# A change to a kernel

A Trainium2 kernel in Tile. Each change is traced through the code before it is run; then its result is given, and at the end why.

## The inputs

From the reference program:

~~~python
D_MODEL = 2048
BATCH = 1
SEQ = 512
DEPTH = 1
DEC_BATCH = 8
DEC_SEQ = 8
PAST_LEN = 2048
PAGE_SIZE = 128
N_HEADS = 32
N_KV_HEADS = 8
HEAD_DIM = 64
Q_PER_KV = N_HEADS // N_KV_HEADS
ATTN_WIDTH = N_HEADS * HEAD_DIM
KV_WIDTH = N_KV_HEADS * HEAD_DIM
WINDOW = 128
SSM_EXPAND = 2
SSM_WIDTH = SSM_EXPAND * D_MODEL
SSM_HEAD_DIM = 64
SSM_HEADS = SSM_WIDTH // SSM_HEAD_DIM
SSM_GROUPS = 8
HEADS_PER_GROUP = SSM_HEADS // SSM_GROUPS
D_STATE = 128
CONV_W = 4
CONV_DIM = SSM_WIDTH + 2 * SSM_GROUPS * D_STATE
SSD_CHUNK = 128
NORM_EPS = 1e-6
IN_SIZES = (ATTN_WIDTH, KV_WIDTH, KV_WIDTH, ATTN_WIDTH, CONV_DIM, SSM_WIDTH, SSM_HEADS, D_MODEL, D_MODEL)
IN_DIM = sum(IN_SIZES)
kernel_name = "hybrid_swa_sink_alibi_mamba2_gated_merge_step"
_drawn_inputs = setup_inputs
def setup_inputs(seed: int = 0) -> dict:
    key = jax.random.key(seed)
    ks = jax.random.split(key, 20)
    f32 = jnp.float32
    nrm = lambda k, shape, s=1.0: jax.random.normal(k, shape, f32) * s
    dt0 = jnp.exp(jax.random.uniform(ks[10], (DEPTH, SSM_HEADS), f32, math.log(1e-3), math.log(1e-1)))
    return {
        "x_prompt": nrm(ks[0], (BATCH, SEQ, D_MODEL)),
        "x_sample": nrm(ks[1], (DEC_BATCH, DEC_SEQ, D_MODEL)),
        "cache_k": nrm(ks[2], (DEPTH, DEC_BATCH, WINDOW, N_KV_HEADS, HEAD_DIM)),
        "cache_v": nrm(ks[3], (DEPTH, DEC_BATCH, WINDOW, N_KV_HEADS, HEAD_DIM)),
        "state_ssm": nrm(ks[4], (DEPTH, DEC_BATCH, SSM_HEADS, SSM_HEAD_DIM, D_STATE), 0.5),
        "state_conv": nrm(ks[5], (DEPTH, DEC_BATCH, CONV_W - 1, CONV_DIM)),
        "norm_pre": 1.0 + nrm(ks[6], (DEPTH, D_MODEL), 0.05),
        "w_in": nrm(ks[7], (DEPTH, D_MODEL, IN_DIM), D_MODEL ** -0.5),
        "conv_w": nrm(ks[8], (DEPTH, CONV_W, CONV_DIM), CONV_W ** -0.5),
        "conv_b": nrm(ks[9], (DEPTH, CONV_DIM), 0.05),
        "dt_bias": dt0 + jnp.log(-jnp.expm1(-dt0)),
        "a_log": jnp.log(jax.random.uniform(ks[11], (DEPTH, SSM_HEADS), f32, 1.0, 16.0)),
        "d_skip": 1.0 + nrm(ks[12], (DEPTH, SSM_HEADS), 0.1),
        "ssm_norm": 1.0 + nrm(ks[13], (DEPTH, SSM_WIDTH), 0.05),
        "attn_sinks": nrm(ks[14], (DEPTH, N_HEADS), 0.5),
        "w_attn_br": nrm(ks[15], (DEPTH, ATTN_WIDTH, D_MODEL), ATTN_WIDTH ** -0.5),
        "w_ssm_br": nrm(ks[16], (DEPTH, SSM_WIDTH, D_MODEL), SSM_WIDTH ** -0.5),
        "w_out": nrm(ks[17], (DEPTH, D_MODEL, D_MODEL), D_MODEL ** -0.5),
        "norm_post": 1.0 + nrm(ks[18], (DEPTH, D_MODEL), 0.05),
    }
def setup_inputs(seed=0):
    import zlib
    import numpy as np
    out = dict(_drawn_inputs(seed))
    spreads = {}
    factors = {'attn_sinks': 5.843}
    for name, (base, spread) in spreads.items():
        noise = np.random.default_rng([zlib.crc32(name.encode()), seed]).standard_normal(out[name].shape)
        drawn = base * np.exp(spread * noise) if base else spread * noise
        out[name] = __import__('jax').numpy.asarray(drawn.astype(out[name].dtype))
    for name, factor in factors.items():
        out[name] = (out[name] * factor).astype(out[name].dtype)
    return out
~~~

## The kernel

This version passes the check below. Parts that the changes do not touch are left out, as marked.

~~~python
from collections import deque
from contextlib import ExitStack
import numpy as np
import concourse.bacc as bacc
import concourse.bass as bass
import concourse.tile as tile
from concourse import mybir
from concourse.bass_utils import run_bass_kernel_spmd
F32 = mybir.dt.float32
F32R = mybir.dt.float32r
AF = mybir.ActivationFunctionType
ALU = mybir.AluOpType
PSUM = bass.MemoryType.PSUM
DRAM = bass.MemoryType.DRAM
P = 128
D = 2048
KC = 16
TP = 512
TS = 64
T = TP + TS
TH = T // 2
NB = 8
HD = 64
NKV = 8
GQ = 4
NH = 32
SH = 64
SG = 8
NCONV = 48
UK = 8
EPS = 1e-6
FAR = 1e30
Z_A, Z_S, G_A, G_S, KK, VV, QQ, XBC = 0, 16, 48, 64, 80, 84, 88, 104
N_IN = 152
SLOPES = [float(np.exp2(np.float32(-8.0 * (h + 1) / NH))) for h in range(NH)]
C_ID, C_TRI, C_BDT, C_BDO, C_BM, C_II = 0, 128, 256, 320, 384, 388
C_END = 516
A_DP, A_DS, A_SL = 0, 256, 800
A_END = 808
P_NPRE, P_CW, P_CB, P_SN, P_NPOST, P_DS = 0, 16, 208, 256, 288, 304
P_DTB, P_AL, P_SK, P_SKR = 336, 400, 464, 496
P_END = 504
def constants():
# ... lines 44 to 55 left out
    d = i[:, None] + P - np.arange(2 * P)[None, :]
    a[:, A_DP : A_DP + 2 * P] = np.where((d >= 0) & (d < P), d, FAR)
    b_r, g_r, q_r = i // 32, (i // 8) % 4, i % 8
    kb, ks = np.arange(512) // P, np.arange(512) % P
# ... lines 60 to 63 left out
    d2 = np.where((nb[None, :] == b_r[:, None]) & (d2 >= 0), d2, FAR)
    a[:, A_DS : A_DS + 544] = np.concatenate([d1, d2], axis=1)
    for j in range(NKV):
        a[:, A_SL + j] = [-SLOPES[GQ * j + g] for g in g_r]
    return c, a
def rr(gens):
    gens = list(gens)
    while gens:
        for g in list(gens):
            try:
                next(g)
            except StopIteration:
                gens.remove(g)
                continue
            yield
class Prog:
    def __init__(self, tc, io):
        self.tc, self.nc, self.io = tc, tc.nc, io
        self.bg = deque()
        self.rate = 0.0
        self.credit = 0.0
        self.n = 0
        self.plan, self.tiles, self.di, self.si, self.ui = [], {}, 0, 0, 0
    def nm(self, s):
        self.n += 1
        return f"{s}_{self.n}"
    def t(self, pool, shape, tag, dt=F32, bufs=None):
        kw = {} if bufs is None else {"bufs": bufs}
        return pool.tile(list(shape), dt, tag=tag, name=self.nm(tag), **kw)
    def ps(self):
        return self.t(self.pp, (P, 512), "pb", bufs=4)
    def ld(self, out, src):
        self.nc.sync.dma_start(out, src)
    def st(self, dst, src):
        self.nc.sync.dma_start(dst, src)
    def pump(self):
        self.credit += self.rate
        while self.credit >= 1.0 and self.bg:
            self.credit -= 1.0
            self.step()
    def step(self):
        try:
            next(self.bg[0])
        except StopIteration:
            self.bg.popleft()
    def drain(self):
        while self.bg:
            self.step()
        self.credit = 0.0
    def w_dma(self, upto):
        while self.di < min(upto + 1, len(self.plan)):
            raw = self.t(self.wp, (P, UK * P), "wr", bufs=3)
            self.ld(raw, self.plan[self.di])
            self.tiles[self.di] = raw
            self.di += 1
    def w_split(self, upto):
        nc = self.nc
        while self.si < min(upto + 1, len(self.plan)):
            self.w_dma(self.si)
            raw = self.tiles[self.si]
            wh = self.t(self.wp, (P, UK * P), "wh", F32R, bufs=2)
            wl = self.t(self.wp, (P, UK * P), "wl", F32R, bufs=2)
            nc.scalar.copy(wh, raw)
            nc.vector.tensor_sub(wl, raw, wh.bitcast(F32))
            self.tiles[self.si] = (wh, wl)
            self.si += 1
    def dense(self, evac, m=P):
        nc = self.nc
        ps = self.t(self.pp, (P, 2, 512), "pd", bufs=2)
        k = 0
        while k < KC:
            u = self.ui
            self.ui += 1
            self.w_split(u)
            self.w_dma(u + 2)
            wh, wl = self.tiles.pop(u)
            for kk in range(UK * P // m):
                a = wh[:, kk * m : kk * m + m]
                b = wl[:, kk * m : kk * m + m]
                first, last = k == 0, k == KC - 1
                for wt, xt, s in ((a, self.XH, 0), (a, self.XL, 1), (b, self.XH, 2)):
                    for h in range(2):
                        nc.tensor.matmul(
                            ps[0:m, h, :TH],
                            wt,
                            xt[k][:, h * TH : h * TH + TH],
                            start=first and s == 0,
                            stop=last and s == 2,
                        )
                k += 1
                if kk == 1:
                    self.w_split(u + 1)
                    self.w_dma(u + 3)
                self.pump()
        evac(ps[0:m, :, :TH])
    def operand(self, k, src, scale=None):
        nc = self.nc
        xh = self.t(self.xp, (P, T), f"xh{k}", F32R)
        xl = self.t(self.xp, (P, T), f"xl{k}", F32R)
        if scale is None:
            nc.scalar.copy(xh, src)
            nc.vector.tensor_sub(xl, src, xh.bitcast(F32))
        else:
            nc.scalar.activation(xh, src, AF.Identity, scale=scale)
            nc.vector.scalar_tensor_tensor(xl, src, scale, xh.bitcast(F32), ALU.mult, ALU.subtract)
        self.XH[k], self.XL[k] = xh, xl
    def rstd(self, pool, sq, n, dst):
# ... lines 171 to 179 left out
        rp = self.t(pool, (P, 5), "rs_p", bufs=2)
        nc.gpsimd.tensor_tensor(rp, r, self.mhalf[:, 0:5], ALU.pow)
        b1 = self.ps()
        for i in range(4):
            nc.tensor.matmul(
                b1[:, i * P : i * P + P], rp[:, i : i + 1].broadcast_to([P, P]), self.ident, start=True, stop=True
            )
        b2 = self.ps()
        nc.tensor.matmul(
            b2[:, 0:TS], rp[0:TS, 4:5].broadcast_to([TS, P]), self.ident[0:TS, 0:TS], start=True, stop=True
        )
        nc.scalar.copy(dst[:, 0:TP], b1)
        nc.scalar.copy(dst[:, TP:T], b2[:, 0:TS])
    def run(self):
# ... lines 194 to 209 left out
        with ExitStack() as es:
            self.cp = es.enter_context(tc.tile_pool(name="cp", bufs=1))
            self.wp = es.enter_context(tc.tile_pool(name="wp", bufs=2))
            self.xp = es.enter_context(tc.tile_pool(name="xp", bufs=1))
            self.rp = es.enter_context(tc.tile_pool(name="rp", bufs=2))
            self.pp = es.enter_context(tc.tile_pool(name="pp", bufs=2, space=PSUM))
            self.dp = es.enter_context(tc.tile_pool(name="dp", bufs=1, space=DRAM))
# ... lines 217 to 232 left out
            dt = lambda n, s: self.dp.tile(list(s), F32, tag=n, name=n)
# ... lines 234 to 251 left out
    def setup(self, s2, cst):
        nc, io = self.nc, self.io
        p2 = s2.enter_context(self.tc.tile_pool(name="p2", bufs=2))
        self.p2 = p2
        accs = [None, None]
        for k in range(KC):
# ... lines 258 to 271 left out
            else:
                sq = self.t(p2, (P, T), "sq", bufs=4)
                nc.scalar.activation(sq, xr, AF.Square)
                (nc.vector if h else nc.gpsimd).tensor_add(accs[h], accs[h], sq)
        nc.vector.tensor_add(accs[0], accs[0], accs[1])
        self.acc0 = accs[0]
    def rs_evac(self, ps, dst):
        m = ps.shape[0]
        self.nc.vector.tensor_tensor(dst.rearrange("p (a b) -> p a b", a=2), ps, self.RSv[0:m], ALU.mult)
    def dt_evac(self, pd):
# ... lines 282 to 294 left out
        nc.vector.scalar_tensor_tensor(e, x, -1.0, x, ALU.mult, ALU.max)
        nc.scalar.activation(e, e, AF.Exp, scale=-1.0)
        d = self.t(p, (P, 5, SH), "dd", bufs=1)
        nc.vector.tensor_scalar(d, e, 2.0, None, ALU.add)
# ... lines 299 to 311 left out
        ea = self.t(p, (P, SH), "ea", bufs=1)
        nc.scalar.activation(ea, par[:, P_AL : P_AL + SH], AF.Exp)
        adt = self.t(p, (P, 5, SH), "adt", bufs=1)
        nc.vector.scalar_tensor_tensor(
            adt, self.dt, -1.0, ea.unsqueeze(1).broadcast_to([P, 5, SH]), ALU.mult, ALU.mult
        )
        self.adt = adt
    def dt_tail(self):
# ... lines 320 to 325 left out
        nc.tensor.matmul(last[0:TS, 4 * SH : 5 * SH], self.bdo, adt[0:TS, 4], start=True, stop=True)
        at = self.at = self.t(self.cp, (P, 5, SH), "at")
        nc.vector.memset(at, 0.0)
        atf = at.rearrange("p c h -> p (c h)")
        nc.vector.tensor_copy(atf[:, 0 : 4 * SH], cum[:, 0 : 4 * SH])
        nc.vector.tensor_copy(atf[0:TS, 4 * SH :], cum[0:TS, 4 * SH : 5 * SH])
# ... lines 332 to 335 left out
        nc.vector.tensor_sub(decf[0:TS, 4 * SH :], last[0:TS, 4 * SH : 5 * SH], atf[0:TS, 4 * SH :])
        nc.scalar.activation(dec, dec, AF.Exp)
        self.ep = self.t(self.cp, (P, 4 * SH), "ep")
        nc.scalar.activation(self.ep, last[:, 0 : 4 * SH], AF.Exp)
        yield
        es_ps = self.ps()
        for b in range(NB):
            nc.tensor.matmul(
                es_ps[:, b * SH : b * SH + SH],
                self.bdo[:, 8 * b : 8 * b + 1].broadcast_to([TS, P]),
                adt[0:TS, 4],
                start=True,
                stop=True,
            )
        self.es = self.t(self.cp, (P, NB, SH), "es")
        nc.scalar.activation(self.es.rearrange("p b h -> p (b h)"), es_ps, AF.Exp)
        tr, tr2 = self.ps(), self.ps()
        for i in range(4):
            nc.tensor.transpose(tr[0:SH, i * P : i * P + P], at[:, i], self.ident)
        nc.tensor.transpose(tr2[0:SH, 0:TS], at[0:TS, 4], self.ident[0:TS, 0:TS])
        att = self.t(p, (SH, T), "att", bufs=1)
        nc.scalar.copy(att[:, 0:TP], tr[0:SH])
# ... lines 358 to 360 left out
        for h in range(2):
            nc.tensor.matmul(t2[64 * h : 64 * h + 64, 0:SH], self.ident[0:TS, 0:TS], at[0:TS, 4], start=True, stop=True)
        self.eat = self.t(self.cp, (P, SH), "eat")
        nc.scalar.activation(self.eat, t2[:, 0:SH], AF.Exp)
        self.st(self.d_at, att)
        yield
    def stage2(self, s2):
# ... lines 368 to 371 left out
        L = 3 + TP + 11 * NB
        n = L - 3
        def silu_to(dst):
            def f(ps):
                raw = self.t(self.rp, (P, T), "raw", bufs=2)
                self.rs_evac(ps, raw)
                nc.scalar.activation(raw, raw, AF.Silu)
                self.st(dst, raw)
            return f
        def conv_to(m):
            def f(ps):
                s = self.t(p, (P, L), "cs", bufs=3)
                nc.gpsimd.memset(s[:, 0:3], 0.0)
                sv = s[:, 3 + TP : L].rearrange("p (b w) -> p b w", b=NB)
                nc.gpsimd.tensor_copy(
                    sv[:, :, 0:3], scv[:, m * 24 : m * 24 + 24].rearrange("p (b w) -> p b w", b=NB)
                )
# ... lines 389 to 394 left out
                )
                nc.gpsimd.tensor_copy(cvo[:, m, 0:3], s[:, TP : TP + 3])
                nc.gpsimd.tensor_copy(cvo[:, m, 3:27].rearrange("p (b w) -> p b w", b=NB), sv[:, :, 8:11])
                acc = self.t(p, (P, n), "cacc", bufs=2)
                cw = lambda w: par[:, P_CW + 4 * m + w : P_CW + 4 * m + w + 1]
                nc.scalar.activation(acc, s[:, 0:n], AF.Identity, bias=par[:, P_CB + m : P_CB + m + 1], scale=cw(0))
                for w in range(1, 4):
                    nc.vector.scalar_tensor_tensor(acc, s[:, w : w + n], cw(w), acc, ALU.mult, ALU.add)
# ... lines 403 to 409 left out
        def f0(ps):
            self.rstd(self.cp, self.acc0, float(D), self.RS)
            first(ps)
# ... lines 413 to 415 left out
        self.ld(scv, io["scv"])
        self.rate = 0.2
        for c in range(2, 16):
            if c == 3:
                self.bg.append(self.dt_tail())
            self.dense(silu_to(self.d_za[c]))
        self.drain()
        self.rate = 0.0
        for c in range(32):
            self.dense(silu_to(self.d_zs[c]))
# ... lines 426 to 428 left out
    def stage3(self, s3):
        nc, io = self.nc, self.io
        p = self.p3 = s3.enter_context(self.tc.tile_pool(name="p3", bufs=2))
        self.ac = self.t(p, (P, A_END), "ac", bufs=1)
        self.ld(self.ac, io["acst"])
        for i, (src, dst) in enumerate((("ck_nat", "o_ksc"), ("cv_nat", "o_vsc"))):
            for b in range(NB):
                self.st(io[dst][b], io[src][b, 8:])
        self.rate = 0.72
        KV = {}
        QJ = {}
        def k_evac(jj):
            def f(ps):
                raw = self.t(self.rp, (P, T), "raw", bufs=2)
                self.rs_evac(ps, raw)
                self.st(io["o_k"][jj], raw[:, 384:T])
                for h in range(2):
                    kh = self.t(p, (P, T), "kh", F32R, bufs=3)
                    kl = self.t(p, (P, T), "kl", F32R, bufs=3)
                    s, o = slice(64 * h, 64 * h + 64), slice(64 - 64 * h, 128 - 64 * h)
                    nc.scalar.copy(kh[s], raw[s])
                    nc.vector.tensor_sub(kl[s], raw[s], kh[s].bitcast(F32))
                    nc.scalar.copy(kh[o], raw[s])
                    nc.vector.tensor_sub(kl[o], raw[s], kh[s].bitcast(F32))
                    KV[2 * jj + h] = [kh, kl]
            return f
        def v_evac(jj):
            def f(ps):
                raw = self.t(self.rp, (P, T), "raw", bufs=2)
                self.rs_evac(ps, raw)
                self.st(io["o_v"][jj], raw[:, 384:T])
                self.vraw = raw
            return f
        def v_tail(jj):
            raw = self.vraw
            tr, tn = self.ps(), self.ps()
            for i in range(4):
                nc.tensor.transpose(tr[:, i * P : i * P + P], raw[:, i * P : i * P + P], self.ident)
            for u in range(2):
                nc.tensor.transpose(tn[0:32, u * P : u * P + P], raw[:, TP + 32 * u : TP + 32 * u + 32], self.ident)
            vh = self.t(p, (P, 4, P), "vh", F32R, bufs=2)
            vl = self.t(p, (P, 4, P), "vl", F32R, bufs=2)
            trv = tr.rearrange("p (c n) -> p c n", c=4)
            nc.scalar.copy(vh, trv)
            nc.vector.tensor_sub(vl, trv, vh.bitcast(F32))
            vn = self.t(p, (32, 2, P), "vn", bufs=2)
            nc.scalar.copy(vn.rearrange("p c n -> p (c n)"), tn[0:32, 0 : 2 * P])
            for h in range(2):
                KV[2 * jj + h] += [vh, vl, vn]
        def q_evac(j, c):
            def f(ps):
                raw = self.t(self.rp, (P, T), "raw", bufs=2)
                self.rs_evac(ps, raw)
                if c == 0:
                    QJ[j] = ([], self.t(p, (P, 2, 4, GQ, 8), "q2s", F32R, bufs=2))
                for h in range(2):
                    g = 2 * c + h
                    q2 = self.t(p, (P, TP), "q2", F32R, bufs=6)
                    s, o = slice(64 * h, 64 * h + 64), slice(64 - 64 * h, 128 - 64 * h)
                    nc.scalar.activation(q2[s], raw[s, 0:TP], AF.Copy, scale=0.125)
                    nc.vector.scalar_tensor_tensor(
                        q2[o], raw[s, 0:TP], 0.125, q2[s].bitcast(F32), ALU.mult, ALU.subtract
                    )
                    rs = raw[s, TP:T].rearrange("p (u b w) -> p u b w", u=2, b=4)
                    qs = QJ[j][1][:, :, :, g, :]
                    nc.scalar.activation(qs[s], rs, AF.Copy, scale=0.125)
                    nc.vector.scalar_tensor_tensor(qs[o], rs, 0.125, qs[s].bitcast(F32), ALU.mult, ALU.subtract)
                    QJ[j][0].append(q2)
            return f
        ready = [0]
        def master():
            prev = None
            for j in range(NKV):
                while ready[0] <= j:
                    yield
                bias = self.t(p, (P, GQ, 2 * P), "bias", bufs=1)
                for g in range(GQ):
                    nc.gpsimd.tensor_scalar(
                        bias[:, g], self.ac[:, A_DP : A_DP + 2 * P], -SLOPES[GQ * j + g], None, ALU.mult
                    )
                bs = self.t(p, (P, 544), "bs", bufs=1)
                nc.gpsimd.tensor_scalar(
                    bs, self.ac[:, A_DS : A_DS + 544], self.ac[:, A_SL + j : A_SL + j + 1], None, ALU.mult
                )
                for i in range(6):
                    st = {}
                    if i < 4:
                        f, b = self.a_front(j, i, bias, KV[j], QJ[j], st), self.a_back(j, i, KV[j], st)
                    else:
                        f, b = self.s_front(j, i - 4, bs, KV[j], QJ[j], st), self.s_back(j, i - 4, KV[j], st)
                    yield from rr([f] if prev is None else [f, prev])
                    prev = b
            yield from prev
        self.bg.append(master())
        for jj in range(4):
            self.dense(k_evac(jj))
            self.dense(v_evac(jj))
            for h in range(2):
                j = 2 * jj + h
                for c in range(2):
                    self.dense(q_evac(j, c))
                    if h == 0 and c == 0:
                        v_tail(jj)
                ready[0] = j + 1
        for c in range(2):
            self.dense(self.g_evac(self.d_ga[c]))
        self.drain()
    def g_evac(self, dst):
        def f(ps):
            raw = self.t(self.rp, (P, T), "raw", bufs=2)
            self.rs_evac(ps, raw)
            self.st(dst, raw)
        return f
    def za_load(self, j, c0, n, st):
        za = self.t(self.p3, (64, GQ, P), "za", bufs=3)
        src = self.d_za[2 * j : 2 * j + 2].rearrange("c (h p) t -> p (c h) t", p=64)
        self.ld(za[:, :, 0:n], src[:, :, c0 : c0 + n])
        st["za"] = za
    def za_store(self, j, c0, n, st):
        dst = self.d_a[2 * j : 2 * j + 2].rearrange("c (h p) t -> p (c h) t", p=64)
        self.st(dst[:, :, c0 : c0 + n], st["za"][:, :, 0:n])
    def a_front(self, j, i, bias, kv, q, st):
        nc, p = self.nc, self.p3
        KH, KL = kv[0], kv[1]
        sk = self.par[:, P_SK + GQ * j : P_SK + GQ * j + GQ]
        nk = P if i == 0 else 2 * P
        k0 = max(0, (i - 1) * P)
        sm = self.t(p, (P, 4, GQ), "sm4", bufs=3)
        S = st["S"] = self.t(p, (P, GQ, 2 * P), "s", bufs=2)
        for pr in range(2):
            ps = self.ps()
            for g2 in range(2):
                pv = ps[:, g2 * 2 * P : g2 * 2 * P + nk]
                w = q[0][2 * pr + g2][:, i * P : i * P + P]
                nc.tensor.matmul(pv, w, KH[:, k0 : k0 + nk], start=True, stop=False)
                nc.tensor.matmul(pv, w, KL[:, k0 : k0 + nk], start=False, stop=True)
            for g2 in range(2):
                g = 2 * pr + g2
                nc.vector.tensor_tensor_reduce(
                    S[:, g, 0:nk],
                    ps[:, g2 * 2 * P : g2 * 2 * P + nk],
                    bias[:, g, 2 * P - nk : 2 * P],
                    1.0,
                    sk[:, g : g + 1],
                    ALU.add,
                    ALU.max,
                    sm[:, 0, g : g + 1],
                )
            if pr == 0:
                yield
        nc.vector.tensor_scalar(sm[:, 1], sm[:, 0], -1.0, None, ALU.mult)
        nc.vector.tensor_add(sm[:, 2], sk, sm[:, 1])
        for g in range(GQ):
            s = S[:, g, 0:nk]
            nc.scalar.activation(s, s, AF.Exp, bias=sm[:, 1, g : g + 1], accum_out=sm[:, 3, g : g + 1])
        nc.scalar.activation(sm[:, 2], sm[:, 2], AF.Exp)
        self.za_load(j, i * P, P, st)
        yield
        nc.vector.tensor_add(sm[:, 3], sm[:, 3], sm[:, 2])
        nc.vector.reciprocal(sm[:, 2], sm[:, 3])
        for g in range(GQ):
            s = S[:, g, 0:nk]
            nc.gpsimd.tensor_scalar(s, s, sm[:, 2, g : g + 1], None, ALU.mult)
        yield
    def a_back(self, j, i, kv, st):
        nc, p = self.nc, self.p3
        vh, vl = kv[2], kv[3]
        vs = slice(64 * (j % 2), 64 * (j % 2) + 64)
        kb = 1 if i == 0 else 2
        b0 = max(0, i - 1)
        S = st["S"]
        pt = []
        for b in range(kb):
            tp = self.ps()
            for g in range(GQ):
                nc.tensor.transpose(tp[:, g * P : g * P + P], S[:, g, b * P : b * P + P], self.ident)
            ph = self.t(p, (P, 512), "ph", F32R, bufs=2)
            pl = self.t(p, (P, 512), "pl", F32R, bufs=2)
            nc.scalar.copy(ph, tp)
            nc.vector.tensor_sub(pl, tp, ph.bitcast(F32))
            pt.append((ph, pl))
            yield
        po = self.ps()
        for b in range(kb):
            ph, pl = pt[b]
            h, l = vh[:, b0 + b, vs], vl[:, b0 + b, vs]
            nc.tensor.matmul(po[0:64], h, ph, start=b == 0, stop=False)
            nc.tensor.matmul(po[0:64], l, ph, start=False, stop=False)
            nc.tensor.matmul(po[0:64], h, pl, start=False, stop=b == kb - 1)
        za = st["za"]
        nc.vector.tensor_mul(za, po[0:64].rearrange("p (g n) -> p g n", g=GQ), za)
        self.za_store(j, i * P, P, st)
        yield
    def s_front(self, j, u, bs, kv, q, st):
        nc, io, p = self.nc, self.io, self.p3
        KH, KL = kv[0], kv[1]
        cr = self.t(p, (P, TP), "cr", bufs=1)
        for h in range(2):
            self.ld(cr[64 * h : 64 * h + 64], io["ckT"][j][:, u * TP : u * TP + TP])
        cv = st["cv"] = self.t(p, (P, 4, HD), "cv", bufs=2)
        self.ld(cv, io["cv"][j][:, 4 * u : 4 * u + 4])
        self.za_load(j, TP + 32 * u, 32, st)
        ch = self.t(p, (P, 544), "ch", F32R, bufs=1)
        cl = self.t(p, (P, 544), "cl", F32R, bufs=1)
        nc.scalar.copy(ch[:, 0:TP], cr)
        nc.vector.tensor_sub(cl[:, 0:TP], cr, ch[:, 0:TP].bitcast(F32))
        ns = slice(TP + 32 * u, TP + 32 * u + 32)
        nc.gpsimd.tensor_copy(ch[:, TP:544], KH[:, ns])
        nc.gpsimd.tensor_copy(cl[:, TP:544], KL[:, ns])
        yield
        s = st["S"] = self.t(p, (P, 544), "ss", bufs=1)
        m = self.t(p, (P, 8), "sm", bufs=2)
        w = q[1][:, u].rearrange("p b g w -> p (b g w)")
        skr = self.par[:, P_SKR + j : P_SKR + j + 1]
        for x in range(2):
            c = slice(272 * x, 272 * x + 272)
            ps = self.ps()
            nc.tensor.matmul(ps[:, 0:272], w, ch[:, c], start=True, stop=False)
            nc.tensor.matmul(ps[:, 0:272], w, cl[:, c], start=False, stop=True)
            nc.vector.tensor_tensor_reduce(
                s[:, c], ps[:, 0:272], bs[:, c], 1.0, m[:, 0:1] if x else skr, ALU.add, ALU.max, m[:, x : x + 1]
            )
        nc.vector.tensor_scalar(m[:, 2:3], m[:, 1:2], -1.0, None, ALU.mult)
        nc.scalar.activation(s, s, AF.Exp, bias=m[:, 2:3], accum_out=m[:, 3:4])
        nc.scalar.activation(m[:, 4:5], skr, AF.Exp, bias=m[:, 2:3])
        yield
        nc.vector.tensor_add(m[:, 5:6], m[:, 3:4], m[:, 4:5])
        nc.vector.reciprocal(m[:, 6:7], m[:, 5:6])
        nc.gpsimd.tensor_scalar(s, s, m[:, 6:7], None, ALU.mult)
        yield
    def s_back(self, j, u, kv, st):
        nc, p = self.nc, self.p3
        vs = slice(64 * (j % 2), 64 * (j % 2) + 64)
        s, cv, za, vn = st["S"], st["cv"], st["za"], kv[4]
        tp, tn = self.ps(), self.ps()
        for b in range(4):
            nc.tensor.transpose(tp[:, b * P : b * P + P], s[:, b * P : b * P + P], self.ident)
        nc.tensor.transpose(tn[0:32, 0:P], s[:, TP:544], self.ident)
        pt = self.t(p, (P, 512), "pt", bufs=1)
        nc.scalar.copy(pt, tp)
        pn = self.t(p, (32, P), "pn", bufs=1)
        nc.scalar.copy(pn, tn[0:32, 0:P])
        yield
        yield
        po = self.ps()
        for b in range(4):
            nc.tensor.matmul(po[0:64, 0:P], cv[:, b], pt[:, b * P : b * P + P], start=b == 0, stop=False)
        nc.tensor.matmul(po[0:64, 0:P], vn[:, u, vs], pn, start=False, stop=True)
        zv = za[:, :, 0:32].rearrange("p g (b w) -> p g b w", b=4)
        pv = po[0:64, 0:P].rearrange("p (b g w) -> p g b w", b=4, g=GQ)
        nc.vector.tensor_mul(zv, pv, zv)
        self.za_store(j, TP + 32 * u, 32, st)
        yield
    def stage4(self, s4):
        self.p4 = s4.enter_context(self.tc.tile_pool(name="p4", bufs=2))
        self.cm = self.t(self.p4, (P, NB * 136), "cm", F32R, bufs=1)
        self.nc.gpsimd.memset(self.cm.bitcast(F32), 0.0)
        def master():
            prev, extra = None, None
            self.G = {}
            self.group_load(0)
            blocks = [(g, c) for g in range(SG) for c in range(5)]
            for b in blocks + [None]:
                gens = []
                if prev:
                    g, c = prev[0]
                    gens.append(self.d_back(g, c, prev[1]) if c < 4 else self.e_back(g, prev[1]))
                if b:
                    st = {}
                    g, c = b
                    gens.append(self.d_front(g, c, st) if c < 4 else self.e_front(g, st))
                if extra:
                    gens.append(extra)
                    extra = None
                yield from rr(gens)
                if prev and prev[0][1] == 4:
                    extra = self.d_norm(prev[0][0])
                prev = (b, st) if b else None
            yield from extra
        self.bg.append(master())
        self.rate = 0.62
        for c in range(2, 16):
            self.dense(self.g_evac(self.d_ga[c]))
        for c in range(16):
            self.dense(self.g_evac(self.d_gs[c]))
        self.drain()
    def group_load(self, g):
        p = self.p4
        xs = [self.t(p, (P, T), "xs", bufs=8) for _ in range(4)]
        B = self.t(p, (P, T), "B", bufs=2)
        C = self.t(p, (P, T), "C", bufs=2)
        self.ld(B, self.d_xc[32 + g])
        self.ld(C, self.d_xc[40 + g])
        for f in range(4):
            self.ld(xs[f], self.d_xc[4 * g + f])
        self.G[g] = {"xs": xs, "B": B, "C": C, "S": None}
    def hb(self, ap, m=P):
        return ap.unsqueeze(2).broadcast_to([m, 8, HD])
    def d_front(self, g, c, st):
        nc, p, G = self.nc, self.p4, self.G[g]
        xs, B, C = G["xs"], G["B"], G["C"]
        bl = slice(c * P, c * P + P)
        h8 = slice(8 * g, 8 * g + 8)
        at = st["at"] = self.t(p, (P, 8, P), "att", bufs=2)
        self.ld(at, self.d_at[h8, bl].unsqueeze(0).broadcast_to([P, 8, P]))
        ps = self.ps()
        for f in range(4):
            nc.tensor.transpose(ps[:, f * P : f * P + P], xs[f][:, bl], self.ident)
        xdt = st["xdt"] = self.t(p, (P, 8, HD), "xdt", bufs=2)
        nc.vector.tensor_tensor(xdt, ps.rearrange("p (h d) -> p h d", h=8), self.hb(self.dt[:, c, h8]), ALU.mult)
        xde = st["xde"] = self.t(p, (P, 8, HD), "xde", bufs=2)
        nc.gpsimd.tensor_tensor(xde, xdt, self.hb(self.dec[:, c, h8]), ALU.mult)
        for f in range(4):
            dc = self.par[:, P_DS + 4 * g + f : P_DS + 4 * g + f + 1]
            nc.scalar.activation(xs[f][:, bl], xs[f][:, bl], AF.Identity, scale=dc)
        yield
        cb = self.ps()
        nc.tensor.matmul(cb[:, 0:P], B[:, bl], C[:, bl], start=True, stop=True)
        nc.tensor.transpose(cb[:, P : 2 * P], B[:, bl], self.ident)
        cbm = self.t(p, (P, P), "cbm", bufs=2)
        nc.vector.tensor_mul(cbm, cb[:, 0:P], self.tri)
        bt = st["bt"] = self.t(p, (P, P), "bt", bufs=2)
        nc.scalar.copy(bt, cb[:, P : 2 * P])
        for h in range(8):
            hh = 8 * g + h
            nc.gpsimd.tensor_scalar(at[:, h], at[:, h], self.at[:, c, hh : hh + 1], 0.0, ALU.subtract, ALU.min)
        nc.scalar.activation(at, at, AF.Exp)
        if c > 0:
            e2 = st["e2"] = self.t(p, (P, 4, P), "e2", bufs=1)
            for h in range(2):
                src = self.d_at[h8, bl].rearrange("(c two) t -> two c t", two=2)[h : h + 1]
                self.ld(e2[64 * h : 64 * h + 64], src.broadcast_to([64, 4, P]))
            nc.scalar.activation(e2, e2, AF.Exp)
        yield
        nc.vector.tensor_tensor(at, at, cbm.unsqueeze(1).broadcast_to([P, 8, P]), ALU.mult)
        yield
    def d_back(self, g, c, st):
        nc, p, G = self.nc, self.p4, self.G[g]
        xs, C = G["xs"], G["C"]
        bl = slice(c * P, c * P + P)
        at, xdt, xde, bt = st["at"], st["xdt"], st["xde"], st["bt"]
        if c > 0:
            ye = self.ps()
            for f in range(4):
                nc.tensor.matmul(
                    ye[:, f * P : f * P + P], G["S"][:, f * P : f * P + P], C[:, bl], start=True, stop=True
                )
            e2 = st["e2"]
            nc.vector.tensor_mul(e2, ye.rearrange("p (f n) -> p f n", f=4), e2)
            for f in range(4):
                nc.gpsimd.tensor_add(xs[f][:, bl], xs[f][:, bl], e2[:, f])
            yield
        pst = self.ps()
        nc.tensor.matmul(pst, bt, xde.rearrange("p h d -> p (h d)"), start=True, stop=True)
        S2 = self.t(p, (P, TP), "S", bufs=2)
        if c == 0:
            nc.scalar.copy(S2, pst)
        else:
            nc.gpsimd.tensor_tensor(
                S2.rearrange("p (h d) -> p h d", h=8),
                G["S"].rearrange("p (h d) -> p h d", h=8),
                self.hb(self.ep[:, c * SH + 8 * g : c * SH + 8 * g + 8]),
                ALU.mult,
            )
            nc.vector.tensor_add(S2, S2, pst)
        G["S"] = S2
        yield
        yi = self.ps()
        for h in range(8):
            f, r = h // 2, 64 * (h % 2)
            nc.tensor.matmul(yi[r : r + 64, f * P : f * P + P], xdt[:, h], at[:, h], start=True, stop=True)
            if h == 3:
                yield
        for f in range(4):
            nc.vector.tensor_add(xs[f][:, bl], yi[:, f * P : f * P + P], xs[f][:, bl])
        if c == 3:
            self.st(self.io["o_sp"][g], S2)
        yield
    def e_front(self, g, st):
        nc, p, G = self.nc, self.p4, self.G[g]
        xs, B, C = G["xs"], G["B"], G["C"]
        sc = slice(TP, T)
        h8 = slice(8 * g, 8 * g + 8)
        if g + 1 < SG:
            self.group_load(g + 1)
        ats = st["ats"] = self.t(p, (TS, 8, TS), "ats", bufs=1)
        self.ld(ats, self.d_at[h8, sc].unsqueeze(0).broadcast_to([TS, 8, TS]))
        ps = self.ps()
        for f in range(4):
            nc.tensor.transpose(ps[0:TS, f * P : f * P + P], xs[f][:, sc], self.ident)
        xdts = st["xdts"] = self.t(p, (P, 8, HD), "xdt", bufs=2)[0:TS]
        nc.vector.tensor_tensor(
            xdts, ps[0:TS].rearrange("p (h d) -> p h d", h=8), self.hb(self.dt[0:TS, 4, h8], TS), ALU.mult
        )
        xde = st["xdes"] = self.t(p, (P, 8, HD), "xde", bufs=2)[0:TS]
        nc.gpsimd.tensor_tensor(xde, xdts, self.hb(self.dec[0:TS, 4, h8], TS), ALU.mult)
        for f in range(4):
            dc = self.par[:, P_DS + 4 * g + f : P_DS + 4 * g + f + 1]
            nc.scalar.activation(xs[f][:, sc], xs[f][:, sc], AF.Identity, scale=dc)
        cmv = self.cm.rearrange("p (b w) -> p b w", b=NB)
        cv = C[:, sc].rearrange("p (b w) -> p b w", b=NB)
        nc.scalar.copy(cmv[:, :, 0:8], cv)
        nc.vector.tensor_sub(cmv[:, :, 64:72], cv, cmv[:, :, 0:8].bitcast(F32))
        yield
        cb = self.ps()
        nc.tensor.matmul(cb[0:TS, 0:TS], B[:, sc], C[:, sc], start=True, stop=True)
        nc.tensor.transpose(cb[0:TS, P : 2 * P], B[:, sc], self.ident)
        cbm = self.t(p, (P, P), "cbm", bufs=2)
        nc.vector.tensor_mul(cbm[0:TS, 0:TS], cb[0:TS, 0:TS], self.bdt)
        bts = st["bts"] = self.t(p, (TS, P), "bts", bufs=1)
        nc.scalar.copy(bts, cb[0:TS, P : 2 * P])
        for h in range(8):
            hh = 8 * g + h
            nc.gpsimd.tensor_scalar(
                ats[:, h], ats[:, h], self.at[0:TS, 4, hh : hh + 1], 0.0, ALU.subtract, ALU.min
            )
        nc.scalar.activation(ats, ats, AF.Exp)
        yield
        nc.vector.tensor_tensor(ats, ats, cbm[0:TS, 0:TS].unsqueeze(1).broadcast_to([TS, 8, TS]), ALU.mult)
        yield
    def e_stack(self, u, st):
        nc, p = self.nc, self.p4
        us = slice(32 * u, 32 * u + 32)
        xdf = st["xdes"].rearrange("p h d -> p (h d)")
        bts = st["bts"]
        x3 = self.t(p, (96, TP), "x3", F32R, bufs=1)
        nc.scalar.copy(x3[0:32], xdf[us])
        nc.scalar.copy(x3[32:64], xdf[us])
        nc.vector.tensor_sub(x3[64:96], xdf[us], x3[us].bitcast(F32))
        b3 = self.t(p, (96, P), "b3", F32R, bufs=1)
        other = slice(32 - 32 * u, 64 - 32 * u)
        nc.scalar.copy(b3[us], bts[us])
        nc.scalar.copy(b3[64:96], bts[us])
        nc.vector.tensor_sub(b3[other], bts[us], b3[us].bitcast(F32))
        bm = self.t(p, (96, 4, P), "bm", F32R, bufs=1)
        nc.vector.tensor_tensor(
            bm,
            b3.bitcast(F32).unsqueeze(1).broadcast_to([96, 4, P]),
            self.bm.unsqueeze(2).broadcast_to([96, 4, P]),
            ALU.mult,
        )
        return x3, bm
    def e_back(self, g, st):
        nc, io, p, G = self.nc, self.io, self.p4, self.G[g]
        xs, C = G["xs"], G["C"]
        h8 = slice(8 * g, 8 * g + 8)
        ats, xdts = st["ats"], st["xdts"]
        S0, SHL = {}, {}
        def load(b):
            s0 = S0[b] = self.t(p, (P, TP), "s0", bufs=2)
            self.ld(s0, io["sst"][g, :, b])
        def split(b):
            h = self.t(p, (P, TP), "sh", F32R, bufs=2)
            l = self.t(p, (P, TP), "sl", F32R, bufs=1)
            nc.scalar.copy(h, S0[b])
            nc.vector.tensor_sub(l, S0[b], h.bitcast(F32))
            SHL[b] = h, l
        load(0)
        load(1)
        x3, bm = self.e_stack(0, st)
        split(0)
        yield
        yp = self.ps()
        for b in range(NB):
            if b == 4:
                x3, bm = self.e_stack(1, st)
            if b + 1 < NB:
                split(b + 1)
            h, l = SHL.pop(b)
            cm = self.cm[:, b * P : b * P + P]
            nc.tensor.matmul(yp, cm, h, start=b == 0, stop=False)
            nc.tensor.matmul(yp, cm, l, start=False, stop=b == NB - 1)
            ps = self.ps()
            nc.tensor.matmul(ps, bm[:, b % 4], x3, start=True, stop=True)
            sn = self.t(p, (P, TP), "sn", bufs=2)
            nc.gpsimd.tensor_tensor(
                sn.rearrange("p (h d) -> p h d", h=8),
                S0[b].rearrange("p (h d) -> p h d", h=8),
                self.hb(self.es[:, b, h8]),
                ALU.mult,
            )
            nc.vector.tensor_add(sn, sn, ps)
            self.st(io["o_ss"][g, :, b], sn)
            if b + 2 < NB:
                load(b + 2)
            yield
        yi = self.ps()
        for h in range(8):
            nc.tensor.matmul(yi[0:TS, h * HD : h * HD + HD], ats[:, h], xdts[:, h], start=True, stop=True)
        y2f = self.t(p, (P, 4, P), "e2", bufs=1).rearrange("p f n -> p (f n)")
        y2 = y2f.rearrange("p (h d) -> p h d", h=8)
        nc.vector.tensor_tensor(y2, yp.rearrange("p (h d) -> p h d", h=8), self.hb(self.eat[:, h8]), ALU.mult)
        nc.vector.tensor_add(y2f[0:TS], yi[0:TS], y2f[0:TS])
        z = G["z"] = []
# ... lines 923 to 934 left out
    def d_norm(self, g):
# ... lines 936 to 938 left out
        for f in range(4):
# ... lines 940 to 948 left out
            else:
                nc.gpsimd.tensor_add(acc, acc, sq)
            yield
        ss = [self.ps(), self.ps()]
# ... lines 953 to 962 left out
        nc.vector.tensor_scalar(r, r, 1.0 / 512, EPS, ALU.mult, ALU.add)
        nc.gpsimd.tensor_tensor(r, r, self.mhalf[0:TS], ALU.pow)
        self.st(d[1].rearrange("(p c) -> p c", p=TS), r)
        rs = self.t(p, (P, T), "gsq", bufs=2)
        self.ld(rs, d[1:2].broadcast_to([P, T]))
        for _ in range(4):
            yield
# ... lines 970 to 974 left out
    def stage5(self, s5):
        nc, io = self.nc, self.io
        p = s5.enter_context(self.tc.tile_pool(name="p5", bufs=1))
        par = self.par
        v2 = lambda t: t.rearrange("p (a b) -> p a b", a=2)
        M = [None] * KC
        def load_ops(src):
            for k in range(KC):
                r = self.t(p, (P, T), "or", bufs=3)
                self.ld(r, src(k))
                self.operand(k, r)
        def gate(src, n):
            sg = self.t(p, (P, T), "sg", bufs=3)
            self.ld(sg, src[n])
            nc.scalar.activation(sg, sg, AF.Sigmoid)
            return sg
        def a_evac(n):
            sg = gate(self.d_ga, n)
            def f(ps):
                M[n] = self.t(p, (P, T), f"m{n}")
                nc.vector.tensor_mul(v2(M[n]), ps, v2(sg))
            return f
        def s_evac(n):
            sg = gate(self.d_gs, n)
            def f(ps):
                nc.vector.tensor_mul(v2(sg), ps, v2(sg))
                nc.gpsimd.tensor_add(M[n], M[n], sg)
            return f
        load_ops(lambda k: self.d_a[k])
# ... lines 1004 to 1012 left out
        O = [None] * KC
        def o_evac(n):
            def f(ps):
                O[n] = self.t(p, (P, T), f"m{n}")
                nc.scalar.activation(v2(O[n]), ps, AF.Identity, scale=par[:, P_NPOST + n : P_NPOST + n + 1])
                if n == 0:
                    nc.scalar.activation(v2(acc), ps, AF.Square)
                else:
                    sq = self.t(p, (P, T), "osq", bufs=2)
                    nc.scalar.activation(v2(sq), ps, AF.Square)
                    nc.gpsimd.tensor_add(acc, acc, sq)
            return f
        X = []
# ... lines 1026 to 1036 left out
        for n in range(KC):
            nc.vector.tensor_mul(O[n], O[n], self.RS)
            (nc.gpsimd if n % 3 == 1 else nc.vector).tensor_add(O[n], O[n], X[n])
            self.st(io["o_y"][:, n], O[n])
_OUT = {
# ... lines 1042 to 1050 left out
def _tiles(w):
    k, n = w.shape
    return w.reshape(k // (UK * P), UK, P, n // P, P).transpose(3, 0, 2, 1, 4).reshape(-1, P, UK * P)
def _lay(i):
# ... lines 1055 to 1077 left out
    feat = lambda v: v.reshape(-1, P).T
    row = lambda v: np.broadcast_to(v, (P, v.shape[0]))
    sinks = f["attn_sinks"][0]
    cw = f["conv_w"][0].reshape(4, NCONV, P).transpose(2, 1, 0).reshape(P, NCONV * 4)
    skr = np.broadcast_to(sinks.reshape(NKV, 1, GQ, 1), (NKV, 4, GQ, 8)).reshape(NKV, P).T
    a["par"] = np.ascontiguousarray(
        np.concatenate(
# ... lines 1085 to 1101 left out
def build(arrays):
    nc = bacc.Bacc("TRN2", target_bir_lowering=False, num_devices=1)
    io = {
        n: nc.dram_tensor(n, v.shape, mybir.dt.from_np(v.dtype), kind="ExternalInput").ap() for n, v in arrays.items()
    }
    for n, s in _OUT.items():
        io[n] = nc.dram_tensor(n, s, F32, kind="ExternalOutput").ap()
    with tile.TileContext(nc) as tc:
        Prog(tc, io).run()
    return nc
# ... lines 1112 to 1132 left out
~~~

## The check

Each version is built for the chip and then run in the instruction-level simulator with its race detector on. The run must end, and the outputs must be finite and agree with the reference within bounds. A version can fail by a data race, a semaphore race, a deadlock, NaN or inf, wrong values, a read of memory that it has not written, or a refusal by the build. The simulator fills memory that was never written with NaN and refuses most reads of bytes that still belong to an earlier tile. Tile gives a tile its slot at its first write; tiles of one tag take their slots in the order in which the code first writes them, while other ready work may be reordered; a deadlock over slots is found when the kernel is built.

## Change 1, to the kernel above

~~~diff
--- before.py
+++ after.py
@@ -504,11 +504,11 @@
                 bias = self.t(p, (P, GQ, 2 * P), "bias", bufs=1)
                 for g in range(GQ):
                     nc.gpsimd.tensor_scalar(
-                        bias[:, g], self.ac[:, A_DP : A_DP + 2 * P], -SLOPES[GQ * j + g], None, ALU.mult
+                        bias[:, g], self.ac[:, A_DP : A_DP + 2 * P], -SLOPES[GQ * j + g], 1.0, ALU.mult, ALU.mult
                     )
                 bs = self.t(p, (P, 544), "bs", bufs=1)
                 nc.gpsimd.tensor_scalar(
-                    bs, self.ac[:, A_DS : A_DS + 544], self.ac[:, A_SL + j : A_SL + j + 1], None, ALU.mult
+                    bs, self.ac[:, A_DS : A_DS + 544], self.ac[:, A_SL + j : A_SL + j + 1], 1.0, ALU.mult, ALU.mult
                 )
                 for i in range(6):
                     st = {}
@@ -588,7 +588,7 @@
         nc.vector.reciprocal(sm[:, 2], sm[:, 3])
         for g in range(GQ):
             s = S[:, g, 0:nk]
-            nc.gpsimd.tensor_scalar(s, s, sm[:, 2, g : g + 1], None, ALU.mult)
+            nc.gpsimd.tensor_scalar(s, s, sm[:, 2, g : g + 1], 1.0, ALU.mult, ALU.mult)
         yield
     def a_back(self, j, i, kv, st):
         nc, p = self.nc, self.p3
@@ -654,7 +654,7 @@
         yield
         nc.vector.tensor_add(m[:, 5:6], m[:, 3:4], m[:, 4:5])
         nc.vector.reciprocal(m[:, 6:7], m[:, 5:6])
-        nc.gpsimd.tensor_scalar(s, s, m[:, 6:7], None, ALU.mult)
+        nc.gpsimd.tensor_scalar(s, s, m[:, 6:7], 1.0, ALU.mult, ALU.mult)
         yield
     def s_back(self, j, u, kv, st):
         nc, p = self.nc, self.p3
@@ -706,7 +706,7 @@
                 prev = (b, st) if b else None
             yield from extra
         self.bg.append(master())
-        self.rate = 0.62
+        self.rate = 0.95
         for c in range(2, 16):
             self.dense(self.g_evac(self.d_ga[c]))
         for c in range(16):
@@ -749,9 +749,7 @@
         nc.vector.tensor_mul(cbm, cb[:, 0:P], self.tri)
         bt = st["bt"] = self.t(p, (P, P), "bt", bufs=2)
         nc.scalar.copy(bt, cb[:, P : 2 * P])
-        for h in range(8):
-            hh = 8 * g + h
-            nc.gpsimd.tensor_scalar(at[:, h], at[:, h], self.at[:, c, hh : hh + 1], 0.0, ALU.subtract, ALU.min)
+        nc.gpsimd.tensor_tensor(at, at, self.at[:, c, h8].unsqueeze(2).broadcast_to([P, 8, P]), ALU.subtract)
         nc.scalar.activation(at, at, AF.Exp)
         if c > 0:
             e2 = st["e2"] = self.t(p, (P, 4, P), "e2", bufs=1)
@@ -760,7 +758,9 @@
                 self.ld(e2[64 * h : 64 * h + 64], src.broadcast_to([64, 4, P]))
             nc.scalar.activation(e2, e2, AF.Exp)
         yield
-        nc.vector.tensor_tensor(at, at, cbm.unsqueeze(1).broadcast_to([P, 8, P]), ALU.mult)
+        nc.vector.scalar_tensor_tensor(
+            at, at, 1.0, cbm.unsqueeze(1).broadcast_to([P, 8, P]), ALU.min, ALU.mult
+        )
         yield
     def d_back(self, g, c, st):
         nc, p, G = self.nc, self.p4, self.G[g]
@@ -837,14 +837,14 @@
         nc.vector.tensor_mul(cbm[0:TS, 0:TS], cb[0:TS, 0:TS], self.bdt)
         bts = st["bts"] = self.t(p, (TS, P), "bts", bufs=1)
         nc.scalar.copy(bts, cb[0:TS, P : 2 * P])
-        for h in range(8):
-            hh = 8 * g + h
-            nc.gpsimd.tensor_scalar(
-                ats[:, h], ats[:, h], self.at[0:TS, 4, hh : hh + 1], 0.0, ALU.subtract, ALU.min
-            )
+        nc.gpsimd.tensor_tensor(
+            ats, ats, self.at[0:TS, 4, h8].unsqueeze(2).broadcast_to([TS, 8, TS]), ALU.subtract
+        )
         nc.scalar.activation(ats, ats, AF.Exp)
         yield
-        nc.vector.tensor_tensor(ats, ats, cbm[0:TS, 0:TS].unsqueeze(1).broadcast_to([TS, 8, TS]), ALU.mult)
+        nc.vector.scalar_tensor_tensor(
+            ats, ats, 1.0, cbm[0:TS, 0:TS].unsqueeze(1).broadcast_to([TS, 8, TS]), ALU.min, ALU.mult
+        )
         yield
     def e_stack(self, u, st):
         nc, p = self.nc, self.p4
~~~

### Trace

1. Hunks in order.
 - `master` in stage3: the `bias` and `bs` builds on GpSimd gain a second operation, `1.0` with `ALU.mult`. Tags and shapes stay.
 - `a_front` and `s_front`: the normalising `tensor_scalar` on `S[:, g, 0:nk]` and `s` gains the same second multiply.
 - `stage4`: `self.rate` goes from 0.62 to 0.95.
 - `d_front`: eight GpSimd subtract-and-min instructions on `at[:, h]` become one `tensor_tensor` subtract over `[128, 8, 128]`. The later product becomes `scalar_tensor_tensor` with `min` 1.0, then multiply by `cbm`.
 - `e_front`: the same on `ats`, `[64, 8, 64]`, with `self.at[0:TS, 4, h8]`.
 No pool tag, bank, semaphore or DMA is altered.

2. The second multiplies. `bias` is `d * -slope * 1.0`, and a product by 1.0 is unchanged in fp32. The largest entry, FAR = 1e30 times a slope below 1, stays finite. In `bs` and `s` the first scalar is a `[P, 1]` pointer and the second an immediate; the removed `d_front` line had the same mixture (`self.at[...]`, `0.0`). All operands are SBUF tiles, so the GpSimd ban on PSUM is not met. Values and addresses are identical here.

3. The rate. `dense` calls `self.pump()` once for each k, 16 times, and stage4 runs 14 + 16 = 30 denses, so 480 pumps. At 0.62 that buys about 297 background steps, at 0.95 about 456; `self.drain()` issues whatever is left. Could the new interleaving strand a slot? Stage4's denses use `pd`, `wr`, `wh`, `wl`, and `raw` through `g_evac`; the printed master code uses `pb` and tags of pool `p4`. The first writes of each tag therefore keep their relative order, since the master is one generator and the denses are one sequence. The denses store to `d_ga` and `d_gs`, while the master reads `d_xc`, `d_at` and `io["sst"]`. `d_norm` and the end of `e_back` are partly left out, and the printed lines show no shared tag. Only pacing moves.

4. Operand shapes in `d_front`. `self.at` is `(P, 5, SH)`; `self.at[:, c, h8]` is `[128, 8]`, unsqueezed to `[128, 8, 1]` and broadcast to `[128, 8, 128]`, matching `at`. For c = 0, g = 0 it covers heads 0..7; for c = 3, g = 7, heads 56..63. The removed index `hh = 8 * g + h` picked the same columns. Both inputs start at partition 0, and the output is exactly the first input, element for element. In `e_front`, `self.at[0:TS, 4, h8]` becomes `[64, 8, 64]`, matching `ats`.

5. Who wrote those bytes? `dt_tail` clears all of `at` with `nc.vector.memset(at, 0.0)` and copies `cum` into it. Stage2 drains `dt_tail` before its z_s loop, so the read follows the write in the code and Tile tracks the dependency. The DMA load of `at` from `d_at` precedes the subtract on the same tile, also tracked. Reads are of written memory.

6. Order of the new chain: GpSimd subtract, ScalarE `Exp`, VectorE `scalar_tensor_tensor`, all on tile `at`. Each crosses engines on one tile, and Tile places those waits. `cbm` is an SBUF tile, so the last instruction has two SBUF tensor inputs, both starting at partition 0: the different-quadrant hang condition is absent. Removing seven of eight GpSimd instructions removes no wait written by hand.

7. Algebra on the kept triangle. `at[s, h, t]` becomes cum[t] - cum[s]. `adt` is `self.dt * -1.0 * ea`, with dt the softplus and `ea` an exponential, so cum falls with t. Where s <= t the difference is at most zero, the exponential is at most 1, and `min` 1.0 leaves it alone. So min-then-exp and exp-then-min agree there in exact terms.

8. The masked triangle, s > t: the difference is now positive, and the old `ALU.min` with 0.0 stood before `Exp`. Can it exceed about 88.7, where fp32 exp overflows? From the inputs, `a_log` is the log of a uniform draw in 1..16, so A reaches nearly 16. `dt_bias` is the inverse softplus of dt0, log-uniform in 1e-3..1e-1. The dt projection of a normalised row has spread near 1 (`w_in` is scaled by `D_MODEL ** -0.5`), so the mean dt is about 1.6 times dt0. Most of `dt_evac` is left out; the estimate takes it as the softplus that its printed lines begin.

9. Numbers. A head with A = 12 and dt0 = 0.06 has a mean step of about 12 * 0.06 * 1.6 = 1.15; over a 128-step chunk that is about 147. At t = 0, s = 127 the exponent is then near 146. The threshold is A * dt0 above roughly 88.7 / (127 * 1.6) = 0.44. Averaging over the draws, about 13% of heads pass it, so eight or so of 64. Some head over the threshold is close to certain.

10. What does `nc.scalar.activation(at, at, AF.Exp)` then write? An exponent of 146 has no finite fp32 exponential, so +inf goes into `at`. The Trainium skill describes clamping and saturation cubics in the activation tables, but does not give exp's high-saturation constant; fp32 exp as ordinarily computed returns inf. The instruction covers the whole tile, masked half included, so the mask cannot prevent that write.

11. Does the inf reach the output? `ALU.min` with 1.0 turns inf into 1, and `cbm` is `cb * tri`, zero where s > t, so the product is 0. No inf * 0 occurs, and `yi` gets finite operands. The final outputs would therefore be finite and correct; what remains is the inf standing in `at` between `Exp` and the VectorE instruction.

12. `e_front` for comparison: `at` row 4 sums within eight-step sequences, per `bdo` and `bdt`. Across sequences the difference is bounded by one eight-step sum, about 8 * 16 * 0.1 * 1.6 = 20 on average at the extreme. A few large draws might double it, still under 88. This hunk most likely stays finite.

13. Weighing. Races, slots, shapes, unwritten reads and the rate all close on printed lines. One non-finite value is near certain, in `d_front` on any schedule: the masked half of `at` after `Exp`, already in group 0 or a later one depending on which heads decay fast. It is contained before the output, so the result hangs on whether an inf in an intermediate is refused. The listed failure covers inf on the way as well as in an output, while the check's wording names only outputs; that leaves real uncertainty. The forecast is that the run stops at the `Exp` on `at` with a non-finite value, a pass being the main alternative.

Verdict before the run: it produces NaN or inf (chance of passing: 36 in 100).

### Result

The version produced NaN or inf.

~~~text
NonfiniteError: dt.float32@att_1867_17887_set:[[1024, 128], [1, 1024]]_acted has 4029 nonfinite elements, 3.073883056640625%
~~~

## Trying a fix

Step 10 found this fault. In the message, `att` with `[[1024, 128], [1, 1024]]` is the `[128, 8, 128]` tile `at` of `d_front`, and the 4029 elements are 3.07% of its 131072. The clamp must precede `Exp`; `e_front` has the same slip.

~~~diff
--- before.py
+++ after.py
@@ -751,4 +751,5 @@
         nc.scalar.copy(bt, cb[:, P : 2 * P])
         nc.gpsimd.tensor_tensor(at, at, self.at[:, c, h8].unsqueeze(2).broadcast_to([P, 8, P]), ALU.subtract)
+        nc.vector.tensor_scalar(at, at, 0.0, None, ALU.min)
         nc.scalar.activation(at, at, AF.Exp)
         if c > 0:
@@ -841,4 +842,5 @@
             ats, ats, self.at[0:TS, 4, h8].unsqueeze(2).broadcast_to([TS, 8, TS]), ALU.subtract
         )
+        nc.vector.tensor_scalar(ats, ats, 0.0, None, ALU.min)
         nc.scalar.activation(ats, ats, AF.Exp)
         yield
~~~

With every exponent at most 0, `Exp` stays finite in both tiles, and the kept triangle is unchanged. The single GpSimd subtract and the fused product remain; their `min` with 1.0 is now idle. Each front gains one in-place VectorE instruction, with no new tile, and Tile orders it between GpSimd and ScalarE. The remaining risk is a race or wrong value later in stage4, under rate 0.95, that the early stop hid. It looks small. Chance of passing: 93 in 100.

The patched version passed the check.

The pass confirms that the two clamps together are enough, on the simulator only, since the patched version was not run on a chip. It cures the overflow at its source. The `at` clamp was not tested without the `ats` clamp, so no run shows that the latter was needed. The patch gives up the folding of the clamp into the product: each front has an additional VectorE pass, and both `ALU.min` with 1.0 are left redundant. The single GpSimd subtracts and the rate stay.

## Why change 1 failed

The deciding rule is fp32 range, and the simulator refuses a non-finite intermediate. Before the change, `0.0, ALU.subtract, ALU.min` held every exponent at or below zero ahead of `Exp`.

On a chip (not run) probably only the checker objects: `ALU.min` with 1.0 would turn +inf into 1, and `cbm` is zero there.

The trace in hindsight. The forecast was right. Steps 8 to 10 decided it: positive masked differences, an estimate well past 88.7, and `Exp` writing the whole tile. Recounted, 127 * 1.152 is about 146, the threshold is 0.44, and the 13% of heads holds.

Step 13 is loose in "the check's wording names only outputs": that holds for the sentence that asks for finite outputs, but the list of failures has "NaN or inf" with no such limit, as the same step says. The result settles that doubt, since a contained intermediate was refused, and settles step 10's doubt as far as the simulator's `Exp` goes.

Steps 8 and 9 rested on an estimate with most of `dt_evac` left out. Step 12's finite `ats` stays open: the message names only `att`, and the patched version clamps `ats` as well.

To carry over. When a clamp moves from before an `Exp` to after it, bound the exponent over the whole tile, masked half included, because this simulator refuses a non-finite intermediate even where later lines remove it.
